# A change to a kernel

A Trainium2 kernel in raw Bass. Each change is traced through the code before it is run; then its result is given, and at the end why.

## The inputs

From the reference program:

~~~python
D_MODEL = 1024
BATCH = 1
SEQ = 1024
DEPTH = 1
CHUNK = 64
Q_BLOCK = 128
HEAD_DIM = 64
DA_HEADS = 4
DA_VDIM = 2 * HEAD_DIM
DA_QK_WIDTH = DA_HEADS * 2 * HEAD_DIM
DA_WIDTH = DA_HEADS * DA_VDIM
SB_HEADS = 8
SB_WIDTH = SB_HEADS * HEAD_DIM
MIX_WIDTH = DA_WIDTH + SB_WIDTH
IN_WIDTH = 2 * DA_QK_WIDTH + DA_WIDTH + 3 * SB_WIDTH
ROPE_THETA = 500000.0
ROPE_DIM = HEAD_DIM // 4
PEER_HEADS = 8
PEER_QDIM = 256
PEER_HALF = PEER_QDIM // 2
N_KEYS = 128
N_EXPERTS = N_KEYS * N_KEYS
PEER_TOPK = 16
PEER_TOKEN_BLOCK = 128
EPS = 1e-6
kernel_name = "hybrid_diffattn_stickbreaking_peer"
_drawn_inputs = setup_inputs
def setup_inputs(seed: int = 0) -> dict:
    key = jax.random.key(seed)
    ks = jax.random.split(key, 12)
    f32 = jnp.float32
    nrm = lambda k, shp, sc: jax.random.normal(k, shp, f32) * sc
    return {
        "x": nrm(ks[0], (BATCH, SEQ, D_MODEL), 1.0),
        "norm1_g": 1.0 + nrm(ks[1], (DEPTH, D_MODEL), 0.02),
        "w_in": nrm(ks[2], (DEPTH, D_MODEL, IN_WIDTH), D_MODEL ** -0.5),
        "da_qk_norm_g": 1.0 + nrm(ks[3], (DEPTH, 2, HEAD_DIM), 0.02),
        "da_lambda": nrm(ks[4], (DEPTH, 4, HEAD_DIM), 0.1),
        "da_subln_g": 1.0 + nrm(ks[5], (DEPTH, DA_VDIM), 0.02),
        "w_out": nrm(ks[6], (DEPTH, MIX_WIDTH, D_MODEL), MIX_WIDTH ** -0.5),
        "norm2_g": 1.0 + nrm(ks[7], (DEPTH, D_MODEL), 0.02),
        "peer_wq": nrm(ks[8], (DEPTH, D_MODEL, PEER_HEADS * PEER_QDIM), D_MODEL ** -0.5),
        "peer_keys": nrm(ks[9], (DEPTH, PEER_HEADS, 2, N_KEYS, PEER_HALF), PEER_HALF ** -0.5),
        "peer_u": nrm(ks[10], (DEPTH, N_EXPERTS, D_MODEL), D_MODEL ** -0.5),
        "peer_v": nrm(ks[11], (DEPTH, N_EXPERTS, D_MODEL), PEER_HEADS ** -0.5),
    }
def setup_inputs(seed=0):
    import zlib
    import numpy as np
    out = dict(_drawn_inputs(seed))
    spreads = {}
    factors = {'da_lambda': 126.824, 'da_subln_g': 2.898, 'norm2_g': 4.259}
    for name, (base, spread) in spreads.items():
        noise = np.random.default_rng([zlib.crc32(name.encode()), seed]).standard_normal(out[name].shape)
        drawn = base * np.exp(spread * noise) if base else spread * noise
        out[name] = __import__('jax').numpy.asarray(drawn.astype(out[name].dtype))
    for name, factor in factors.items():
        out[name] = (out[name] * factor).astype(out[name].dtype)
    return out
~~~

## The kernel

This version passes the check below. Parts that the changes do not touch are left out, as marked.

~~~python
import concourse.bass as bass
from concourse import mybir
from contextlib import ExitStack
F = mybir.dt.float32
R = mybir.dt.float32r
U32 = mybir.dt.uint32
ACT = mybir.ActivationFunctionType
ALU = mybir.AluOpType
AX = mybir.AxisListType
P = 128
T = 1024
D = 1024
C = D // P
TB = T // P
HALF = 512
PEER_HEADS = 8
# ... lines 17 to 23 stand in the diff
    G = 6
    ITEMS = 8
    HD = 64
    NH = HALF // HD
    ROT = HD // 4 // 2
    with ExitStack() as c:
        def sb(name, shape, dt=F):
            return c.enter_context(nc.sbuf_tensor(name, shape, dt))
        def sem(name):
            return c.enter_context(nc.semaphore(name))
# ... lines 34 to 86 left out
        def _(sp):
# ... lines 88 to 105 left out
            sp.dma_start(gain[:, :], norm_g_d.unsqueeze(0).to_broadcast([P, D])).then_inc(small_in, 16)
            sp.dma_start(qk_gain[:, :, :], qk_g_d.unsqueeze(0).to_broadcast([P, 2, HD])).then_inc(small_in, 16)
# ... lines 108 to 149 left out
        def _(act):
# ... lines 151 to 162 left out
            for tb in range(TB + 1):
                if tb < TB:
# ... lines 165 to 167 left out
                    act.activation(spare[:, :, :].rearrange("p a b -> p (a b)"), x[:, tb % 4], ACT.Square,
                                   accum_out=ss[:, tb:tb + 1]).then_inc(ss_ok, 1)
# ... lines 170 to 174 left out
            for g in range(G):
                for k in range(ITEMS):
# ... lines 177 to 183 left out
                    else:
                        slot = out_slot(stored)
                        act.wait_ge(pr_ok, n + 1)
                        act.activation(slot, pr_ps[:, n % 4], ACT.Copy,
                                       scale=HD ** -0.5 if g == 3 else 1.0).then_inc(st_ok, 1)
# ... lines 189 to 200 left out
        def _(dve):
# ... lines 202 to 219 left out
            for g in range(2):
# ... lines 221 to 228 left out
                flat = qk[:, g].rearrange("p b (h d) -> p (b h) d", d=HD)
# ... lines 230 to 297 left out
def route(nc, a_hi, a_lo, x_first, ident, x_d, w_out_d, norm_g_d, wq_d, keysT_d, h_d, score_d):
# ... lines 299 to 301 left out
    with ExitStack() as c:
        def sb(name, shape, dt=F):
            return c.enter_context(nc.sbuf_tensor(name, shape, dt))
        def sem(name):
            return c.enter_context(nc.semaphore(name))
# ... lines 307 to 310 left out
        xs = sb("xs", [P, 2, D])
# ... lines 312 to 328 left out
        added = sem("h_added")
# ... lines 330 to 344 left out
        def _(sp):
            def load_w(g):
                src = w_out_d[:, g * HALF:(g + 1) * HALF] if g < 2 else wq_d[:, (g - 2) * HALF:(g - 1) * HALF]
                if g:
                    sp.wait_ge(w_lo_ok, 4 * g)
                sp.dma_start(w_raw[:, :, :], src.rearrange("(c p) n -> p c n", p=P)).then_inc(w_in, 16)
            load_w(0)
            sp.dma_start(h[:, :, :], x_d.rearrange("(b p) n -> p b n", p=P)).then_inc(x_in, 16)
            sp.dma_start(gain[:, :], norm_g_d.unsqueeze(0).to_broadcast([P, D])).then_inc(small_in, 16)
# ... lines 354 to 356 left out
            for tb in range(TB):
                sp.wait_ge(added, TB + tb + 1)
# ... lines 359 to 373 left out
        def _(pool):
            pool.memset(neg_half[:, :], -0.5).then_inc(const_ok, 1)
            pool.wait_ge(const_ok, 1)
            def split_low(g):
                for part in range(4):
                    s = slice(2 * part, 2 * part + 2)
                    pool.wait_ge(w_hi_ok, g + 1)
                    pool.tensor_tensor(w_lo[:, g % 2, s], w_raw[:, s], w_hi[:, g % 2, s].bitcast(F),
                                       ALU.subtract).then_inc(w_lo_ok, 1)
# ... lines 383 to 393 left out
        def _(act):
            def split_high(g):
# ... lines 396 to 398 left out
                act.activation(w_hi[:, g % 2], w_raw[:, :, :], ACT.Copy).then_inc(w_hi_ok, 1)
            def squares(tb):
                act.wait_ge(added, TB + tb + 1)
                if tb >= 2:
                    act.wait_ge(tr_ok, tb - 1)
                act.activation(xs[:, tb % 2], h[:, tb], ACT.Square,
                               accum_out=ss[:, tb:tb + 1]).then_inc(ss_ok, 1)
            def take_block(tb):
                act.wait_ge(tr_ok, tb + 1)
                act.activation(a_hi[:, :, tb * P:(tb + 1) * P], tr_ps[:, :, :], ACT.Copy).then_inc(hi_ok, 1)
# ... lines 409 to 417 left out
            for n in range(SCORED):
# ... lines 419 to 421 left out
                act.activation(qT[:, n % 2], pr_ps[:, n % 4], ACT.Copy).then_inc(q_ok, 1)
# ... lines 423 to 425 left out
        def _(dve):
            def add(g, tb):
# ... lines 428 to 430 left out
                dve.tensor_tensor(h[:, tb, s], h[:, tb, s], pr_ps[:, n % 4], ALU.add).then_inc(added, 1)
            def mean(tb):
                dve.wait_ge(ss_ok, tb + 1)
                dve.tensor_scalar(ss[:, tb:tb + 1], ss[:, tb:tb + 1], 1.0 / D, EPS, ALU.mult,
# ... lines 435 to 441 stand in the diff
                dve.wait_ge(hi_ok, tb + 1)
                s = slice(tb * P, (tb + 1) * P)
                dve.tensor_tensor(a_lo[:, :, s], tr_ps[:, :, :], a_hi[:, :, s].bitcast(F),
                                  ALU.subtract).then_inc(lo_ok, 1)
            dve.wait_ge(x_in, 16)
            for tb in range(TB):
                add(0, tb)
# ... lines 449 to 463 left out
        def _(pe):
            def out_item(g, tb):
                n = ITEMS * g + tb
                if n >= 4:
                    pe.wait_ge(added, n - 3)
                rows = slice(tb * P, (tb + 1) * P)
                passes = [(a[:, ch, rows], w[:, g % 2, ch]) for ch in range(C)
# ... lines 471 to 473 left out
                last.then_inc(pr_ok, 1)
            def turn(tb):
                pe.wait_ge(xs_ok, tb + 1)
# ... lines 477 to 483 stand in the diff
                g, k = 2 + n // ITEMS, n % ITEMS
                if n >= 4:
                    pe.wait_ge(q_ok, n - 3)
                wide = slice((k % 2) * HALF, (k % 2) * HALF + HALF)
                cols = slice(k // 2 * P, k // 2 * P + P)
                passes = [(w[:, g % 2, ch, cols], a[:, ch, wide]) for ch in range(C)
# ... lines 490 to 517 left out
def hidden(nc, x_hi, x_lo, x_first, iota, iota16, ident, uT_d, u_d, score_d, hid_d, gate_d, pick_v, pick_act,
           blocks=TB):
    H = PEER_HEADS
    SLOTS = 16
    TOK = P // SLOTS
    BATCH = TOK // 2
    STAGE = 64
    PER = STAGE // TOK
# ... lines 526 to 537 stand in the diff
        stage = sb("stage", [P, 2, NK, STAGE])
        row_hot = sb("row_hot", [P, 2, BATCH, NK], R)
        col_hot = sb("col_hot", [P, 2, BATCH, NK])
        col_hi = sb("col_hi", [P, 2, BATCH, NK], R)
        col_lo = sb("col_lo", [P, 2, BATCH, NK], R)
        score = sb("score", [P, 2 * H, NK])
        cand = score.rearrange("p (h x) (y b) -> p h (x y) b", x=2, b=K)
        top = sb("top", [P, H, 2, K])
        top_ix = sb("top_ix", [P, H, 2, K], U32)
        top_ixf = sb("top_ixf", [P, H, 2, K])
# ... lines 548 to 554 stand in the diff
        row_t = sb("row_t", [P, P])
        col_t = sb("col_t", [P, P])
# ... lines 557 to 571 stand in the diff
        hid_ok = sem("hid_ok")
        hid_out = [sem("hid_out0"), sem("hid_out1")]
        col_ok = sem("col_ok")
        col_hi_ok = sem("col_hi_ok")
        col_lo_ok = sem("col_lo_ok")
        gate_mm = sem("gate_mm")
        gate_ok = sem("gate_ok")
        stage_out = [sem("stage_out0"), sem("stage_out1")]
        ranked = sem("ranked")
        looked = sem("looked")
# ... lines 582 to 727 stand in the diff
            def keys_first_values(tb):
                reached(score_in, 16 * (tb + 1))
                for h, half in streams:
                    last = dve.max(top[:, h, half, 0:8], score[:, 2 * h + half])
                last.then_inc(ranked, 1)
            def keys_first_indices(tb):
                reached(ranked, RANKS * tb + 1)
                for h, half in streams:
                    last = dve.max_index(top_ix[:, h, half, 0:8], top[:, h, half, 0:8], score[:, 2 * h + half])
# ... lines 737 to 753 left out
            def pair_sums(tb):
                reached(ranked, RANKS * tb + 5)
                dve.tensor_copy(top_ixf[:, :, :, :], top_ix[:, :, :, :])
                dve.tensor_tensor(cand[:, :, :, :], top[:, :, 0].unsqueeze(3).to_broadcast([P, H, K, K]),
                                  top[:, :, 1].unsqueeze(2).to_broadcast([P, H, K, K]),
                                  ALU.add).then_inc(ranked, 1)
# ... lines 760 to 776 left out
            def pairs_second(tb):
# ... lines 778 to 780 left out
                last.then_inc(tables, 1)
                dve.wait_ge(tables, TABLES * tb + 1)
                dve.tensor_tensor(share[:, :, :], best[:, :, :],
                                  best[:, :, 0:1].to_broadcast([P, H, K]), ALU.subtract).then_inc(ranked, 1)
# ... lines 785 to 792 left out
            def sum_shares(tb):
# ... lines 794 to 796 left out
                dve.tensor_reduce(total[:, 0], share[:, :, :], AX.X, ALU.add).then_inc(ranked, 1)
                dve.wait_ge(ranked, RANKS * tb + 13)
                dve.reciprocal(total[:, 1], total[:, 0]).then_inc(looked, 1)
                dve.wait_ge(looked, LOOKS * tb + 1)
                dve.tensor_tensor(share[:, :, :], share[:, :, :],
                                  total[:, 1].unsqueeze(2).to_broadcast([P, H, K]), ALU.mult)
            def look_up(tb, half):
                n = LOOKS * tb + 1 + 3 * half
                dve.wait_ge(looked, n)
                dve.tensor_tensor(cand[:, :, :, :], pick_partf[:, half].unsqueeze(3).to_broadcast([P, H, K, K]),
                                  iota16[:, :].unsqueeze(1).unsqueeze(1).to_broadcast([P, H, K, K]),
                                  ALU.is_equal).then_inc(looked, 1)
                dve.wait_ge(looked, n + 1)
                dve.tensor_tensor(cand[:, :, :, :], cand[:, :, :, :],
                                  top_ixf[:, :, half].unsqueeze(2).to_broadcast([P, H, K, K]),
                                  ALU.mult).then_inc(looked, 1)
# ... lines 813 to 823 stand in the diff
                dve.wait_ge(tables, TABLES * tb + 2)
                dve.tensor_tensor(g_lo[:, :], turn_ps[:, 2], g_hi[:, :].bitcast(F),
                                  ALU.subtract).then_inc(tables, 1)
                dve.wait_ge(tables, TABLES * tb + 3)
            def rank(tb, s):
# ... lines 829 to 853 left out
                    look_up(tb, 0)
                if s == 13:
# ... lines 856 to 902 stand in the diff
                pe.wait_ge(looked, LOOKS * (tb + 1))
# ... lines 904 to 943 stand in the diff
    HD = 64
    units = [(h, i) for h in range(HEADS_A) for i in range(TB)]
# ... lines 946 to 948 left out
    SCALE = HD ** -0.5
    LAMBDA_INIT = 0.8 - 0.6
    PER = 4
# ... lines 952 to 958 left out
    with ExitStack() as c:
        def sb(name, shape, dt=F):
            return c.enter_context(nc.sbuf_tensor(name, shape, dt))
        def sem(name):
            return c.enter_context(nc.semaphore(name))
# ... lines 964 to 1035 left out
        def _(sp):
# ... lines 1037 to 1042 left out
            sp.dma_start(lam[:, :, :], lam_d.unsqueeze(0).to_broadcast([P, 4, HD])).then_inc(small_in, 16)
            sp.dma_start(sub_g[:, :], sub_g_d.unsqueeze(0).to_broadcast([P, P])).then_inc(small_in, 16)
            load_pair(1)
            sp.dma_start(v[:, :, :], v_d.rearrange("(b p) n -> p b n", p=P)).then_inc(v_in, 16)
# ... lines 1047 to 1064 left out
        def _(act):
            def exps(u):
                h, i = units[u]
                for part in range(2):
# ... lines 1069 to 1072 left out
                    act.activation(prob[:, u % 3, part, 0:(i + 1) * P], s_ps[:, m % 2, 0:(i + 1) * P], ACT.Exp,
                                   scale=SCALE, bias=npeak[:, m % 4:m % 4 + 1],
                                   accum_out=zsum[:, u % 4, part:part + 1]).then_inc(p_ok, 1)
# ... lines 1076 to 1131 left out
        def _(dve):
# ... lines 1133 to 1238 left out
            def mix_low_b(k):
# ... lines 1240 to 1243 left out
                dve.tensor_tensor(mix_lo[rows, 4 + h // 2, s], o_half(k)[rows, :],
                                  mix_hi[rows, 4 + h // 2, s].bitcast(F), ALU.subtract).then_inc(lob_ok, 1)
# ... lines 1246 to 1253 left out
        def _(pe):
# ... lines 1255 to 1260 left out
            def scores_a(u):
                h, i = units[u]
                for part in range(2):
# ... lines 1264 to 1268 left out
                    scores(s_ps[:, m % 2], slice(part * HD, part * HD + HD), h % 2, i, mask_da).then_inc(s_ok, 1)
# ... lines 1270 to 1345 left out
                if n >= 2:
                    values_b(n - 2)
def weigh(nc, v_d, hid_d, gate_d, h_d, pick_v, pick_act, out_d):
# ... lines 1349 to 1355 stand in the diff
    with ExitStack() as c:
        def sb(name, shape, dt=F):
            return c.enter_context(nc.sbuf_tensor(name, shape, dt))
        def sem(name):
            return c.enter_context(nc.semaphore(name))
        acc = sb("acc", [P, TB, D])
        v_raw = sb("v_raw", [P, 2, J, D])
        v_hi = sb("v_hi", [P, 2, J, D], R)
        v_lo = sb("v_lo", [P, 2, J, D], R)
        act_in = sb("act_in", [P, 2, J, TD])
# ... lines 1366 to 1373 stand in the diff
        a_in = [sem("a_in0"), sem("a_in1")]
        gated = sem("gated")
        v_hi_ok = sem("v_hi_ok")
        v_lo_ok = sem("v_lo_ok")
        a_hi_ok = sem("act_hi_ok")
        a_lo_ok = sem("act_lo_ok")
        part_ok = sem("part_ok")
# ... lines 1381 to 1387 stand in the diff
        def _(sp):
            def load(p, s, first):
                g = 2 * p + s
                cols = bass.ds(J * g, J)
                if not first:
                    sp.wait_ge(a_lo_ok, g - 1)
                sp.dma_start(act_in[:, s], hid_d[cols].rearrange("j i t -> i j t")).then_inc(a_in[s], 16)
                sp.dma_start(gate_in[:, s], gate_d[:, :, cols, :].rearrange("q i j t -> i q j t"))\
                    .then_inc(a_in[s], 16)
                if not first:
                    sp.wait_ge(v_lo_ok, g - 1)
                sp.dma_start(v_raw[:, s], v_d[cols].rearrange("j i d -> i j d")).then_inc(v_in[s], 16)
            load(0, 0, True)
            load(0, 1, True)
            sp.dma_start(acc[:, :, :], h_d.rearrange("(b p) d -> p b d", p=P)).then_inc(h_in, 16)
# ... lines 1403 to 1413 stand in the diff
        def _(act):
            def high(p, s, first):
                g = 2 * p + s
                act.wait_ge(v_in[s], 16 * p + 16)
                if not first:
                    act.wait_ge(part_ok, DENSE * (g - 1))
                act.activation(v_hi[:, s], v_raw[:, s], ACT.Copy).then_inc(v_hi_ok, 1)
                act.wait_ge(gated, g + 1)
                act.activation(a_hi[:, s], act_in[:, s], ACT.Copy).then_inc(a_hi_ok, 1)
# ... lines 1423 to 1428 left out
        def _(pool):
            def low(p, s):
                g = 2 * p + s
                pool.wait_ge(pick_ok, g + 1)
                pool.wait_ge(v_hi_ok, g + 1)
                pool.tensor_tensor(v_lo[:, s], v_raw[:, s], v_hi[:, s].bitcast(F),
                                   ALU.subtract).then_inc(v_lo_ok, 1)
                pool.wait_ge(a_hi_ok, g + 1)
# ... lines 1437 to 1445 stand in the diff
        @block.vector
        def _(dve):
            def gates(p, s):
                dve.wait_ge(a_in[s], 32 * p + 32)
                a = act_in[:, s].rearrange("p j (q t) -> p j q t", t=STAGE)
                dve.tensor_tensor(a, a, gate_in[:, s].rearrange("p q j t -> p j q t"),
                                  ALU.mult).then_inc(gated, 1)
# ... lines 1453 to 1481 stand in the diff
            hand_out(0, 1)
            gates(0, 0)
            dve.wait_ge(h_in, 16)
            body(0, True, False)
            with dve.Fori(1, PAIRS - 1) as p:
                body(p, False, False)
            body(PAIRS - 1, False, True)
        @block.tensor
        def _(pe):
            def group(p, s, first):
# ... lines 1492 to 1494 left out
                for tb in range(DENSE):
                    if tb >= BANKS:
                        pe.wait_ge(added, DENSE * g + tb - BANKS + 1)
                    elif not first:
                        before = tb + BANKS if tb + BANKS < DENSE else tb
                        pe.wait_ge(added, DENSE * (g - 1) + before + 1)
# ... lines 1501 to 1513 left out
def load_constants(nc, pairs):
    with ExitStack() as c:
        const_in = c.enter_context(nc.semaphore("const_in"))
# ... lines 1517 to 1522 left out
def layer(nc, x, norm1_g, w_in, qk_norm_g, lam, subln_g, w_out, norm2_g, wq, keysT, uT, u, v, ident_d, iota_d,
          mask_da_d, mask_sb_d, cos_d, sin_d, out):
    def dram(name, shape):
        return nc.dram_tensor(name, shape, F, kind="Internal").ap()
    qT_d = dram("qT_d", [8, P, T])
    kT_d = dram("kT_d", [8, P, T])
    val_d = dram("val_d", [T, D])
    h_d = dram("h_d", [T, D])
    score_d = dram("score_d", [TB, P, 2 * PEER_HEADS * NK])
# ... lines 1532 to 1539 stand in the diff
            side_hi = sb("side_hi", [P, C, T], R)
            side_lo = sb("side_lo", [P, C, T], R)
            ident = sb("ident", [P, P])
            iota = sb("iota", [P, NK])
# ... lines 1544 to 1550 stand in the diff
        weigh(nc, v, hid_d, gate_d, h_d, pick_v, pick_act, out)
def kernel(x, norm1_g, w_in, da_qk_norm_g, da_lambda, da_subln_g, w_out, norm2_g, peer_wq, peer_keys,
           peer_u, peer_v):
# ... lines 1554 to 1593 left out
~~~

## The check

Each version is built for the chip and then run in the instruction-level simulator with its race detector on. The run must end, and the outputs must be finite and agree with the reference within bounds. A version can fail by a data race, a semaphore race, a deadlock, NaN or inf, wrong values, a read of memory that it has not written, or a refusal by the build. The simulator fills memory that was never written with NaN and refuses most reads of bytes that still belong to an earlier tile. The race detector takes semaphore waits and drains, with what follows from them, as order. Queue order serves between TensorE's matmuls and transposes, except in the row-tile case below; on another engine it does not order a compute instruction's write after an earlier compute instruction's read, whatever the distance. It also counts as data races, when nothing orders them, two engines on one PSUM bank and 32-partition quadrant, reads included; two matmuls from different row tiles of one tiling mode into one bank and quadrant; and two Pool instructions in which different Q7 cores both read or both write the same 16 partitions, the cores being counted from each operand's start partition. A wait on an engine's compute instruction covers its earlier compute instructions. Most reads of SBUF or PSUM bytes last written under another tensor's name are refused, padding included.

## Change 1, to the kernel above

~~~diff
--- before.py
+++ after.py
@@ -17,7 +17,8 @@
 K = 16
 NK = 128
 PICKS = PEER_HEADS * K
-TD = T - P
+GB = 2
+TD = T - GB * P
 LOW = -3.0e38
 EPS = 1e-6
 def project(nc, a_hi, a_lo, ident, cos_d, sin_d, x_d, norm_g_d, w_d, qk_g_d, qT_d, kT_d, v_d):
@@ -435,7 +436,7 @@
                                   ALU.add).then_inc(var_ok, 1)
             def scale(tb):
                 dve.wait_ge(rstd_ok, tb + 1)
-                dve.scalar_tensor_tensor(out=x_first[:, :] if tb == 0 else xs[:, tb % 2], in0=h[:, tb],
+                dve.scalar_tensor_tensor(out=x_first[:, tb] if tb < GB else xs[:, tb % 2], in0=h[:, tb],
                                          scalar=rstd[:, tb:tb + 1], in1=gain[:, :], op0=ALU.mult,
                                          op1=ALU.mult).then_inc(xs_ok, 1)
             def low(tb):
@@ -477,7 +478,7 @@
                 if tb >= 1:
                     pe.wait_ge(lo_ok, tb)
                 for ch in range(C):
-                    src = x_first if tb == 0 else xs[:, tb % 2]
+                    src = x_first[:, tb] if tb < GB else xs[:, tb % 2]
                     last = pe.transpose(tr_ps[:, ch], src[:, ch * P:(ch + 1) * P], ident[:, :])
                 last.then_inc(tr_ok, 1)
             def query_item(n):
@@ -526,12 +527,13 @@
     RANKS = 13
     LOOKS = 7
     W = TD // 2
+    NO_GATES = GB * SLOTS
     with ExitStack() as c:
         def sb(name, shape, dt=F):
             return c.enter_context(nc.sbuf_tensor(name, shape, dt))
         def sem(name):
             return c.enter_context(nc.semaphore(name))
-        u_raw = sb("u_raw", [P, 2, C, P])
+        u_raw = sb("u_raw", [P, C, P])
         u_hi = sb("u_hi", [P, 2, C, P], R)
         u_lo = sb("u_lo", [P, 2, C, P], R)
         hid = sb("hid", [P, 2, TD])
@@ -548,7 +550,7 @@
         best = sb("best", [P, H, K])
         pick = sb("pick", [P, H, K], U32)
         pick_part = sb("pick_part", [P, 2, H, K], U32)
-        pick_partf = sb("pick_partf", [P, 2, H, K])
+        pick_partf = top.rearrange("p h c k -> p c h k")
         expert = sb("expert", [P, 2, H, K])
         share = sb("share", [P, H, K])
         total = sb("total", [P, 2, H])
@@ -557,15 +559,15 @@
         g_hi = sb("g_hi", [P, P], R)
         g_lo = sb("g_lo", [P, P])
         tick = sb("tick", [P, 1])
-        pick_u = sb("pick_u", [P, PICKS], U32)
-        pick_share = sb("pick_share", [P, PICKS])
-        pick_now = sb("pick_now", [P, 2], U32)
-        found = sb("found", [P, 2, D])
+        pick_u = sb("pick_u", [P, GB, PICKS], U32)
+        pick_share = sb("pick_share", [P, GB, PICKS])
+        pick_now = sb("pick_now", [P, GB], U32)
+        found = sb("found", [P, GB, D])
         hid_ps = c.enter_context(nc.psum_tensor("hid_ps", [P, 2, 2, HALF], F))
         gate_ps = c.enter_context(nc.psum_tensor("gate_ps", [P, TOK, NK], F))
         turn_ps = c.enter_context(nc.psum_tensor("turn_ps", [P, 4, P], F))
         score_in = sem("score_in")
-        u_in = [sem("u_in0"), sem("u_in1")]
+        u_in = sem("u_in")
         u_hi_ok = sem("u_hi_ok")
         u_lo_ok = sem("u_lo_ok")
         hid_mm = sem("hid_mm")
@@ -582,146 +584,168 @@
         exped = sem("exped")
         turned = sem("turned")
         tables = sem("tables")
-        pick_ok = sem("pick_ok")
+        pick_ok = [sem("pick_ok0"), sem("pick_ok1")]
         found_in = [sem("found_in0"), sem("found_in1")]
-        dotted = sem("dotted")
+        dotted = [sem("dotted0"), sem("dotted1")]
         pick_gelu = sem("pick_gelu")
         block = c.enter_context(nc.Block())
         @block.sync
         def _(sp):
-            def load_u(j, s):
-                sp.dma_start(u_raw[:, s],
-                             uT_d[bass.ds(j, 1)].rearrange("o p c i -> p (o c) i")).then_inc(u_in[s], 16)
+            def load_u(j):
+                sp.dma_start(u_raw[:, :, :], uT_d[bass.ds(j, 1)].rearrange("o p c i -> p (o c) i"))\
+                    .then_inc(u_in, 16)
             def load_scores(tb):
                 sp.dma_start(score[:, :, :],
                              score_d[bass.ds(tb, 1)].rearrange("o t (h n) -> t (o h) n", n=NK))\
                     .then_inc(score_in, 16)
-            def body(tb, first, ahead, last):
+            def body(tb, first, second, ahead, last):
                 for s in range(SLOTS):
                     j = tb * SLOTS + s
                     if not (last and s >= SLOTS - 2):
-                        sp.wait_ge(u_lo_ok, j + 1)
-                        load_u(j + 2, s % 2)
-                    if first and s == 6:
+                        sp.wait_ge(u_lo_ok, j + 2)
+                        load_u(j + 2)
+                    if first and s == 7:
                         sp.wait_ge(looked, LOOKS)
                         load_scores(1)
-                    if s == (15 if first else 14) and ahead:
+                    if second and s == 1:
+                        sp.wait_ge(looked, LOOKS * 2)
+                        load_scores(2)
+                    if s == (15 if second else 14) and ahead and not first:
                         sp.wait_ge(looked, LOOKS * (tb + 2))
                         load_scores(tb + 2)
                     sp.wait_ge(hid_ok, j + 1)
                     sp.dma_start(hid_d[bass.ds(j, 1)].rearrange("o i t -> i (o t)"),
                                  hid[:, s % 2]).then_inc(hid_out[s % 2], 16)
-                    if not first and s % PER == PER - 1:
-                        sp.wait_ge(gate_ok, j - SLOTS + 1)
-                        sp.dma_start(gate_d[bass.ds(2 * tb - 2 + s // PER, 1)].rearrange("o i j t -> i (o j) t"),
+                    if not (first or second) and s % PER == PER - 1:
+                        sp.wait_ge(gate_ok, j - NO_GATES + 1)
+                        sp.dma_start(gate_d[bass.ds(2 * (tb - GB) + s // PER, 1)].rearrange("o i j t -> i (o j) t"),
                                      stage[:, s // PER]).then_inc(stage_out[s // PER], 16)
             load_scores(0)
-            load_u(0, 0)
-            load_u(1, 1)
-            body(0, True, True, False)
-            with sp.Fori(1, blocks - 2) as tb:
-                body(tb, False, True, False)
-            body(blocks - 2, False, False, False)
-            body(blocks - 1, False, False, True)
+            load_u(0)
+            sp.wait_ge(u_lo_ok, 1)
+            load_u(1)
+            body(0, True, False, True, False)
+            body(1, False, True, True, False)
+            with sp.Fori(2, blocks - 2) as tb:
+                body(tb, False, False, True, False)
+            body(blocks - 2, False, False, False, False)
+            body(blocks - 1, False, False, False, True)
             for s in range(2):
                 sp.wait_ge(hid_out[s], 16 * blocks * SLOTS // 2)
-                sp.wait_ge(stage_out[s], 16 * (blocks - 1))
+                sp.wait_ge(stage_out[s], 16 * (blocks - GB))
         @block.scalar
         def _(act):
             def exponents(tb):
                 act.wait_ge(ranked, RANKS * tb + 10)
                 act.activation(share[:, :, :], share[:, :, :], ACT.Exp).then_inc(exped, 1)
             def round_u(j, s, first):
-                act.wait_ge(u_in[s], 8 * (j - s) + 16)
+                act.wait_ge(u_in, 16 * (j + 1))
                 if not first:
                     act.wait_ge(hid_mm, j - 1)
-                act.activation(u_hi[:, s], u_raw[:, s], ACT.Copy).then_inc(u_hi_ok, 1)
-            def body(tb, first, second, last):
+                act.activation(u_hi[:, s], u_raw[:, :, :], ACT.Copy).then_inc(u_hi_ok, 1)
+            def col_high(j, s, first):
+                for b in range(2):
+                    act.wait_ge(col_ok, 2 * j + b + 1)
+                    if not first:
+                        act.wait_ge(gate_mm, j)
+                    for i in range(BATCH):
+                        t = s * TOK + BATCH * b + i
+                        last = act.activation(col_hi[:, b, i], col_hot[:, b, i], ACT.Copy,
+                                              scale=g_hi[:, t:t + 1].bitcast(F))
+                    last.then_inc(col_hi_ok, 1)
+            def body(tb, phase, last):
                 for s in range(SLOTS):
                     j = tb * SLOTS + s
                     if not (last and s == SLOTS - 1):
-                        round_u(j + 1, (s + 1) % 2, first and s == 0)
-                    if not (first and s < 2):
+                        round_u(j + 1, (s + 1) % 2, phase == 0 and s == 0)
+                    if phase == 0 and s == 6:
+                        exponents(0)
+                    if s == (14 if phase == 0 else 10) and not last:
+                        exponents(tb + 1)
+                    if phase >= GB:
+                        col_high(j - NO_GATES, s, phase == GB and s == 0)
+                    if not (phase == 0 and s < 2):
                         act.wait_ge(hid_out[s % 2], 8 * (j - s % 2))
                     act.wait_ge(hid_mm, j + 1)
                     act.activation(hid[:, s % 2].rearrange("p (h n) -> p h n", h=2),
                                    hid_ps[:, s % 2, :, 0:W], ACT.Gelu).then_inc(hid_ok, 1)
-                    if first and s == 5:
-                        exponents(0)
-                    if s == (13 if first else 10) and not last:
-                        exponents(tb + 1)
-                    if first:
+                    if phase < GB:
                         continue
-                    if not second and s % PER == 0:
-                        act.wait_ge(stage_out[s // PER], 16 * (tb - 1))
-                    act.wait_ge(gate_mm, j - SLOTS + 1)
+                    if phase > GB and s % PER == 0:
+                        act.wait_ge(stage_out[s // PER], 16 * (tb - GB))
+                    act.wait_ge(gate_mm, j - NO_GATES + 1)
                     t0 = (s % PER) * TOK
                     act.activation(stage[:, s // PER, :, t0:t0 + TOK].rearrange("p j t -> p t j"),
                                    gate_ps[:, :, :], ACT.Copy).then_inc(gate_ok, 1)
             round_u(0, 0, True)
-            body(0, True, False, False)
-            body(1, False, True, False)
-            with act.Fori(2, blocks - 1) as tb:
-                body(tb, False, False, False)
-            body(blocks - 1, False, False, True)
-            act.wait_ge(dotted, SLOTS * blocks)
-            act.activation(pick_act[:, :], pick_act[:, :], ACT.Gelu).then_inc(pick_gelu, 1)
+            for tb in range(GB + 1):
+                body(tb, tb, False)
+            with act.Fori(GB + 1, blocks - 1) as tb:
+                body(tb, GB + 1, False)
+            body(blocks - 1, GB + 1, True)
+            for g in range(GB):
+                act.wait_ge(dotted[g], PICKS)
+            act.activation(pick_act[:, :, :], pick_act[:, :, :], ACT.Gelu).then_inc(pick_gelu, 1)
         @block.gpsimd
         def _(pool):
-            def gather(s):
-                pool.indirect_dma_start(found[:, s % 2], None, u_d,
-                                        bass.IndirectOffsetOnAxis(ap=pick_now[:, s % 2:s % 2 + 1], axis=0))\
-                    .then_inc(found_in[s % 2], 16)
-            def body(tb, first, second):
+            def low_u(j, s):
+                pool.wait_ge(u_hi_ok, j + 1)
+                pool.tensor_tensor(u_lo[:, s % 2], u_raw[:, :, :], u_hi[:, s % 2].bitcast(F),
+                                   ALU.subtract).then_inc(u_lo_ok, 1)
+            def gather(g):
+                pool.indirect_dma_start(found[:, g], None, u_d,
+                                        bass.IndirectOffsetOnAxis(ap=pick_now[:, g:g + 1], axis=0))\
+                    .then_inc(found_in[g], 16)
+            def gathers(g, n, past):
+                for k in (n, n + 1):
+                    if 0 <= k < past:
+                        pool.wait_ge(pick_ok[g], k + 1)
+                        gather(g)
+            def body(tb, phase, last):
                 for s in range(SLOTS):
                     j = tb * SLOTS + s
-                    pool.wait_ge(u_hi_ok, j + 1)
-                    pool.tensor_tensor(u_lo[:, s % 2], u_raw[:, s % 2], u_hi[:, s % 2].bitcast(F),
-                                       ALU.subtract).then_inc(u_lo_ok, 1)
-                    if first:
-                        for n in (2 * (s - 7), 2 * (s - 7) + 1):
-                            if 0 <= n < SLOTS:
-                                pool.wait_ge(pick_ok, n + 1)
-                                gather(n)
-                        continue
-                    for b in range(2):
-                        t0 = s * TOK + BATCH * b
-                        pool.wait_ge(col_ok, 2 * (j - SLOTS) + b + 1)
-                        if not (second and s == 0):
-                            pool.wait_ge(gate_mm, j - SLOTS)
-                        if b == 1:
-                            pool.wait_ge(pick_ok, j + 1)
-                        pool.tensor_tensor(col_lo[:, b], col_hot[:, b],
-                                           g_lo[:, t0:t0 + BATCH].unsqueeze(2).to_broadcast([P, BATCH, NK]),
-                                           ALU.mult).then_inc(col_lo_ok, 1)
-                    gather(s)
-            body(0, True, False)
-            body(1, False, True)
-            with pool.Fori(2, blocks) as tb:
-                body(tb, False, False)
+                    if not (last and s == SLOTS - 1):
+                        low_u(j + 1, s + 1)
+                    if phase == 0:
+                        gathers(0, 2 * (s - 7), SLOTS)
+                    elif phase == 1:
+                        gathers(0, j, j + 1)
+                        gathers(1, 2 * s, NO_GATES)
+                    else:
+                        for b in range(2):
+                            t0 = s * TOK + BATCH * b
+                            pool.wait_ge(col_ok, 2 * (j - NO_GATES) + b + 1)
+                            if not (phase == GB and s == 0):
+                                pool.wait_ge(gate_mm, j - NO_GATES)
+                            pool.wait_ge(pick_ok[b], j + 1)
+                            pool.tensor_tensor(col_lo[:, b], col_hot[:, b],
+                                               g_lo[:, t0:t0 + BATCH].unsqueeze(2).to_broadcast([P, BATCH, NK]),
+                                               ALU.mult).then_inc(col_lo_ok, 1)
+                            gather(b)
+            low_u(0, 0)
+            for tb in range(GB + 1):
+                body(tb, tb, False)
+            with pool.Fori(GB + 1, blocks - 1) as tb:
+                body(tb, GB + 1, False)
+            body(blocks - 1, GB + 1, True)
         @block.vector
         def _(dve):
             streams = [(h, half) for h in range(H) for half in range(2)]
             wide = iota[:, :].unsqueeze(1).to_broadcast([P, BATCH, NK])
-            def one_hots(tb, s, second):
-                j = (tb - 1) * SLOTS + s
+            def one_hots(tb, s, first):
+                j = (tb - GB) * SLOTS + s
                 for b in range(2):
                     t0 = s * TOK + BATCH * b
-                    if not (second and s == 0):
+                    if not first:
                         dve.wait_ge(gate_mm, j)
                         dve.wait_ge(col_lo_ok, 2 * j - 1 + b)
+                        dve.wait_ge(col_hi_ok, 2 * j - 1 + b)
                     dve.tensor_tensor(row_hot[:, b], wide,
                                       row_t[:, t0:t0 + BATCH].unsqueeze(2).to_broadcast([P, BATCH, NK]),
                                       ALU.is_equal)
                     dve.tensor_tensor(col_hot[:, b], wide,
                                       col_t[:, t0:t0 + BATCH].unsqueeze(2).to_broadcast([P, BATCH, NK]),
                                       ALU.is_equal).then_inc(col_ok, 1)
-                for b in range(2):
-                    t0 = s * TOK + BATCH * b
-                    dve.wait_ge(col_ok, 2 * j + b + 1)
-                    dve.tensor_tensor(col_hi[:, b], col_hot[:, b],
-                                      g_hi[:, t0:t0 + BATCH].bitcast(F).unsqueeze(2)
-                                      .to_broadcast([P, BATCH, NK]), ALU.mult).then_inc(col_hi_ok, 1)
             def reached(semaphore, value):
                 dve.wait_ge(semaphore, value)
                 dve.memset(tick[:, :], 0.0)
@@ -813,11 +837,11 @@
                 dve.wait_ge(looked, n + 2)
                 dve.tensor_reduce(expert[:, half], cand[:, :, :, :], AX.X, ALU.add).then_inc(looked, 1)
             TABLES = 3
-            def read_tables(tb, second):
-                dve.wait_ge(turned, tb)
-                if not second:
-                    dve.wait_ge(col_hi_ok, 2 * SLOTS * (tb - 1))
-                    dve.wait_ge(col_lo_ok, 2 * SLOTS * (tb - 1))
+            def read_tables(tb, first):
+                dve.wait_ge(turned, tb - GB + 1)
+                if not first:
+                    dve.wait_ge(col_hi_ok, 2 * SLOTS * (tb - GB))
+                    dve.wait_ge(col_lo_ok, 2 * SLOTS * (tb - GB))
                 dve.tensor_copy(row_t[:, :], turn_ps[:, 0])
                 dve.tensor_copy(col_t[:, :], turn_ps[:, 1])
                 dve.tensor_copy(g_hi[:, :], turn_ps[:, 2]).then_inc(tables, 1)
@@ -856,47 +880,56 @@
                     look_up(tb, 1)
             def flat(t):
                 return t.rearrange("p h k -> p (h k)")
-            def keep_picks():
-                dve.wait_ge(looked, LOOKS)
-                dve.scalar_tensor_tensor(out=pick_u[:, :], in0=flat(expert[:, 0]), scalar=float(NK),
+            def keep_picks(g):
+                dve.wait_ge(looked, LOOKS * (g + 1))
+                dve.scalar_tensor_tensor(out=pick_u[:, g], in0=flat(expert[:, 0]), scalar=float(NK),
                                          in1=flat(expert[:, 1]), op0=ALU.mult, op1=ALU.add)
-                dve.scalar_tensor_tensor(out=pick_v[:, :], in0=flat(expert[:, 1]), scalar=float(NK),
+                dve.scalar_tensor_tensor(out=pick_v[:, g], in0=flat(expert[:, 1]), scalar=float(NK),
                                          in1=flat(expert[:, 0]), op0=ALU.mult, op1=ALU.add)
-                dve.tensor_copy(pick_share[:, :], flat(share[:, :, :])).then_inc(tables, 1)
-                dve.wait_ge(tables, 2)
-                for n in range(2):
-                    dve.tensor_copy(pick_now[:, n:n + 1], pick_u[:, n:n + 1]).then_inc(pick_ok, 1)
+                dve.tensor_copy(pick_share[:, g], flat(share[:, :, :])).then_inc(tables, 1)
+                dve.wait_ge(tables, TABLES * g + 2)
+                dve.tensor_copy(pick_now[:, g:g + 1], pick_u[:, g, 0:1]).then_inc(pick_ok[g], 1)
                 dve.memset(tick[:, :], 0.0).then_inc(tables, 1)
-                dve.wait_ge(tables, 3)
-            def dot(n, s, last):
-                dve.wait_ge(found_in[s % 2], 8 * (n - s % 2) + 16)
-                dve.scalar_tensor_tensor(out=found[:, s % 2], in0=found[:, s % 2], scalar=1.0, in1=x_first[:, :],
+                dve.wait_ge(tables, TABLES * g + 3)
+            def dot(g, n, last):
+                dve.wait_ge(found_in[g], 16 * (n + 1))
+                dve.scalar_tensor_tensor(out=found[:, g], in0=found[:, g], scalar=1.0, in1=x_first[:, g],
                                          op0=ALU.mult, op1=ALU.mult,
-                                         accum_out=pick_act[:, bass.ds(n, 1)]).then_inc(dotted, 1)
+                                         accum_out=pick_act[:, g, bass.ds(n, 1)]).then_inc(dotted[g], 1)
                 if not last:
-                    dve.wait_ge(dotted, n + 1)
-                    dve.tensor_copy(pick_now[:, s % 2:s % 2 + 1], pick_u[:, bass.ds(n + 2, 1)]).then_inc(pick_ok, 1)
-            def body(tb, first, second, last):
+                    dve.wait_ge(dotted[g], n + 1)
+                    dve.tensor_copy(pick_now[:, g:g + 1], pick_u[:, g, bass.ds(n + 1, 1)]).then_inc(pick_ok[g], 1)
+            def body(tb, phase, last):
                 for s in range(SLOTS):
-                    if not first:
-                        one_hots(tb, s, second)
-                    if not (first and s == 0):
-                        dot(tb * SLOTS + s - 1, s - 1, last and s == SLOTS - 1)
+                    j = tb * SLOTS + s
+                    if phase == 1 and s:
+                        dot(1, 2 * s - 1, False)
+                    if phase >= GB:
+                        one_hots(tb, s, phase == GB and s == 0)
+                    if not (phase == 0 and s == 0):
+                        dot(0, j - 1, False)
                     if not last:
                         rank(tb + 1, s)
-                if not last:
-                    read_tables(tb + 1, first)
+                    if phase == 1:
+                        dot(1, 2 * s, False)
+                    if phase >= GB:
+                        dot(1, j - 1, False)
+                if phase == 0:
+                    keep_picks(1)
+                elif not last:
+                    read_tables(tb + 1, phase == 1)
             for s in range(SLOTS):
                 rank(0, s)
-            keep_picks()
-            body(0, True, False, False)
-            body(1, False, True, False)
-            with dve.Fori(2, blocks - 1) as tb:
-                body(tb, False, False, False)
-            body(blocks - 1, False, False, True)
-            dot(blocks * SLOTS - 1, SLOTS - 1, True)
+            keep_picks(0)
+            for tb in range(GB + 1):
+                body(tb, tb, False)
+            with dve.Fori(GB + 1, blocks - 1) as tb:
+                body(tb, GB + 1, False)
+            body(blocks - 1, GB + 1, True)
+            for g in range(GB):
+                dot(g, PICKS - 1, True)
             dve.wait_ge(pick_gelu, 1)
-            dve.tensor_tensor(pick_act[:, :], pick_act[:, :], pick_share[:, :], ALU.mult)
+            dve.tensor_tensor(pick_act[:, :, :], pick_act[:, :, :], pick_share[:, :, :], ALU.mult)
         @block.tensor
         def _(pe):
             def turn(tb):
@@ -904,40 +937,40 @@
                 for n, src in enumerate((expert[:, 0], expert[:, 1], share[:, :, :])):
                     last = pe.transpose(turn_ps[:, n], src.rearrange("p h k -> p (h k)"), ident[:, :])
                 last.then_inc(turned, 1)
-            def body(tb, first, second, last):
+            def body(tb, phase, last):
                 for s in range(SLOTS):
                     j = tb * SLOTS + s
                     pe.wait_ge(u_lo_ok, j + 1)
-                    if not (first and s < 2):
+                    if not (phase == 0 and s < 2):
                         pe.wait_ge(hid_ok, j - 1)
                     n = 0
                     for ch in range(C):
                         for w, x in ((u_hi, x_hi), (u_hi, x_lo), (u_lo, x_hi)):
                             for half in range(2):
                                 mm = pe.matmul(hid_ps[:, s % 2, half, 0:W], w[:, s % 2, ch],
-                                               x[:, ch, P + half * W:P + (half + 1) * W],
+                                               x[:, ch, GB * P + half * W:GB * P + (half + 1) * W],
                                                start=n == 0, stop=n == 3 * C - 1)
                             n += 1
                     mm.then_inc(hid_mm, 1)
-                    if s == (15 if first else 14) and not last:
+                    if s == (15 if phase == 1 else 14) and phase and not last:
                         turn(tb + 1)
-                    if first:
+                    if phase < GB:
                         continue
-                    if not (second and s == 0):
-                        pe.wait_ge(gate_ok, j - SLOTS)
+                    if not (phase == GB and s == 0):
+                        pe.wait_ge(gate_ok, j - NO_GATES)
                     for t in range(TOK):
                         b, i = t // BATCH, t % BATCH
                         if i == 0:
-                            pe.wait_ge(col_hi_ok, 2 * (j - SLOTS) + b + 1)
-                            pe.wait_ge(col_lo_ok, 2 * (j - SLOTS) + b + 1)
+                            pe.wait_ge(col_hi_ok, 2 * (j - NO_GATES) + b + 1)
+                            pe.wait_ge(col_lo_ok, 2 * (j - NO_GATES) + b + 1)
                         pe.matmul(gate_ps[:, t], row_hot[:, b, i], col_hi[:, b, i], start=True, stop=False)
                         mm = pe.matmul(gate_ps[:, t], row_hot[:, b, i], col_lo[:, b, i], start=False, stop=True)
                     mm.then_inc(gate_mm, 1)
-            body(0, True, False, False)
-            body(1, False, True, False)
-            with pe.Fori(2, blocks - 1) as tb:
-                body(tb, False, False, False)
-            body(blocks - 1, False, False, True)
+            for tb in range(GB + 1):
+                body(tb, tb, False)
+            with pe.Fori(GB + 1, blocks - 1) as tb:
+                body(tb, GB + 1, False)
+            body(blocks - 1, GB + 1, True)
 def attend(nc, ident, mask_da_d, mask_sb_d, mix_hi, mix_lo, lam_d, sub_g_d, qT_d, kT_d, v_d):
     HEADS_A = 4
     HEADS_B = 8
@@ -1349,7 +1382,7 @@
     J = 2
     STAGE = 64
     GROUPS = NK // J
-    DENSE = TB - 1
+    DENSE = TB - GB
     PICK = PICKS // GROUPS
     PAIRS = GROUPS // 2
     BANKS = 4
@@ -1366,8 +1399,8 @@
         gate_in = sb("gate_in", [P, 2, TD // STAGE, J, STAGE])
         a_hi = sb("act_hi", [P, 2, J, TD], R)
         a_lo = sb("act_lo", [P, 2, J, TD], R)
-        pick_now = sb("pick_now4", [P, 2, PICK], U32)
-        found = sb("found4", [P, 2, PICK, D])
+        pick_now = sb("pick_now4", [P, 2, GB, PICK], U32)
+        found = sb("found4", [P, 2, GB, PICK, D])
         part = c.enter_context(nc.psum_tensor("part", [P, BANKS, D], F))
         h_in = sem("h_in")
         v_in = [sem("v_in0"), sem("v_in1")]
@@ -1381,7 +1414,7 @@
         added = sem("acc_added")
         pick_ok = sem("pick_ok4")
         found_in = [sem("found4_in0"), sem("found4_in1")]
-        picked = sem("picked")
+        picked = [sem("picked0"), sem("picked1")]
         out_ok = sem("out_ok")
         block = c.enter_context(nc.Block())
         @block.sync
@@ -1403,11 +1436,11 @@
             with sp.Fori(1, PAIRS) as p:
                 load(p, 0, False)
                 load(p, 1, False)
-            for tb in list(range(1, TB)) + [0]:
-                if tb:
-                    sp.wait_ge(added, DENSE * (GROUPS - 1) + tb)
+            for tb in list(range(GB, TB)) + list(range(GB)):
+                if tb >= GB:
+                    sp.wait_ge(added, DENSE * (GROUPS - 1) + tb - GB + 1)
                 else:
-                    sp.wait_ge(picked, PICKS)
+                    sp.wait_ge(picked[tb], PICKS)
                 sp.dma_start(out_d[tb * P:(tb + 1) * P, :], acc[:, tb]).then_inc(out_ok, 16)
             sp.wait_ge(out_ok, 16 * TB)
         @block.scalar
@@ -1437,9 +1470,10 @@
                 pool.tensor_tensor(a_lo[:, s], act_in[:, s], a_hi[:, s].bitcast(F),
                                    ALU.subtract).then_inc(a_lo_ok, 1)
                 for n in range(PICK):
-                    pool.indirect_dma_start(found[:, s, n], None, v_d.rearrange("j i d -> (j i) d"),
-                                            bass.IndirectOffsetOnAxis(ap=pick_now[:, s, n:n + 1], axis=0))\
-                        .then_inc(found_in[s], 16)
+                    for b in range(GB):
+                        pool.indirect_dma_start(found[:, s, b, n], None, v_d.rearrange("j i d -> (j i) d"),
+                                                bass.IndirectOffsetOnAxis(ap=pick_now[:, s, b, n:n + 1], axis=0))\
+                            .then_inc(found_in[s], 16)
             with pool.Fori(0, PAIRS) as p:
                 low(p, 0)
                 low(p, 1)
@@ -1453,29 +1487,33 @@
             def adds(g, first, last):
                 for n in range(first, last):
                     dve.wait_ge(part_ok, DENSE * g + n + 1)
-                    dve.tensor_tensor(acc[:, 1 + n], acc[:, 1 + n], part[:, n % BANKS], ALU.add).then_inc(added, 1)
+                    dve.tensor_tensor(acc[:, GB + n], acc[:, GB + n], part[:, n % BANKS], ALU.add).then_inc(added, 1)
             def add_pick(p, s, n, first):
                 k = PICK * (2 * p + s) + n
-                dve.wait_ge(found_in[s], 16 * PICK * (p + 1))
-                if not first:
-                    dve.wait_ge(picked, k)
-                dve.scalar_tensor_tensor(out=acc[:, 0], in0=found[:, s, n], scalar=pick_act[:, bass.ds(k, 1)],
-                                         in1=acc[:, 0], op0=ALU.mult, op1=ALU.add).then_inc(picked, 1)
+                dve.wait_ge(found_in[s], 16 * GB * PICK * (p + 1))
+                for b in range(GB):
+                    if not first:
+                        dve.wait_ge(picked[b], k)
+                    dve.scalar_tensor_tensor(out=acc[:, b], in0=found[:, s, b, n],
+                                             scalar=pick_act[:, b, bass.ds(k, 1)], in1=acc[:, b],
+                                             op0=ALU.mult, op1=ALU.add).then_inc(picked[b], 1)
             def hand_out(p, s):
                 if not (isinstance(p, int) and p == 0):
-                    dve.wait_ge(picked, PICK * (2 * p + s - 1))
-                dve.tensor_copy(pick_now[:, s], pick_v[:, bass.ds(PICK * (2 * p + s), PICK)]).then_inc(pick_ok, 1)
+                    for b in range(GB):
+                        dve.wait_ge(picked[b], PICK * (2 * p + s - 1))
+                dve.tensor_copy(pick_now[:, s], pick_v[:, :, bass.ds(PICK * (2 * p + s), PICK)])\
+                    .then_inc(pick_ok, 1)
             def body(p, first, last):
                 for s in range(2):
                     g = 2 * p + s
                     adds(g, 0, 2)
                     if not (last and s == 1):
                         gates(p + s, 1 - s)
-                    adds(g, 2, 4)
+                    adds(g, 2, 3)
                     add_pick(p, s, 0, first and s == 0)
-                    adds(g, 4, 6)
+                    adds(g, 3, 5)
                     add_pick(p, s, 1, False)
-                    adds(g, 6, DENSE)
+                    adds(g, 5, DENSE)
                     if not last:
                         hand_out(p + 1, s)
             hand_out(0, 0)
@@ -1532,8 +1570,8 @@
     hid_d = dram("hid_d", [NK, P, TD])
     gate_d = dram("gate_d", [TD // 64, P, NK, 64])
     with ExitStack() as outer:
-        pick_v = outer.enter_context(nc.sbuf_tensor("pick_v", [P, PICKS], U32))
-        pick_act = outer.enter_context(nc.sbuf_tensor("pick_act", [P, PICKS], F))
+        pick_v = outer.enter_context(nc.sbuf_tensor("pick_v", [P, GB, PICKS], U32))
+        pick_act = outer.enter_context(nc.sbuf_tensor("pick_act", [P, GB, PICKS], F))
         with ExitStack() as c:
             def sb(name, shape, dt=F):
                 return c.enter_context(nc.sbuf_tensor(name, shape, dt))
@@ -1544,7 +1582,7 @@
             load_constants(nc, [(ident, ident_d), (iota, iota_d)])
             project(nc, side_hi, side_lo, ident, cos_d, sin_d, x, norm1_g, w_in, qk_norm_g, qT_d, kT_d, val_d)
             attend(nc, ident, mask_da_d, mask_sb_d, side_hi, side_lo, lam, subln_g, qT_d, kT_d, val_d)
-            x_first = sb("x_first", [P, D])
+            x_first = sb("x_first", [P, GB, D])
             route(nc, side_hi, side_lo, x_first, ident, x, w_out, norm2_g, wq, keysT, h_d, score_d)
             hidden(nc, side_hi, side_lo, x_first, iota, iota[:, 0:K], ident, uT, u, score_d, hid_d, gate_d,
                    pick_v, pick_act)
~~~

### Trace

1. Hunks in order.
 - `TD = T - GB * P`: TD goes from 896 to 768.
 - `route`: `x_first` is indexed by `tb` for blocks 0 and 1, in `scale` and `turn`.
 - `hidden`, buffers: `u_raw` becomes one slot; `pick_partf` aliases `top`; `pick_u`, `pick_share`, `pick_now` and `found` are indexed by block; `u_in` becomes one semaphore; `pick_ok` and `dotted` become pairs.
 - `hidden`, SP: `load_u` waits `u_lo_ok` at `j + 2`; the loads of `score` move; gate stores start at block 2.
 - `hidden`, ACT: takes over `col_hi` (`col_high`); `exponents` moves.
 - `hidden`, Pool: `low_u` runs one item ahead; two gather streams.
 - `hidden`, DVE: two `dot` streams; `keep_picks(1)`.
 - `hidden`, PE: gates start at block 2.
 - `weigh`: DENSE = 6, two picked blocks, `picked` becomes a pair.
 - `layer`: `pick_v`, `pick_act` and `x_first` gain the GB dimension.

2. Single `u_raw`. Can load j+2 overwrite bytes still being read? `load_u(j + 2)` follows `sp.wait_ge(u_lo_ok, j + 2)`, so `low_u(j+1)` is complete. That subtraction waited on `u_hi_ok` at j+2, so ACT's read is complete too. Loads follow one another fully, so `u_in` at 16*(j+1) counts whole transfers. The slot of `u_hi` is freed by `hid_mm` at j-1 (matmuls 0..j-2). This holds.

3. The `tables` count. Block 0: `pairs_second` gives 1, `keep_picks(0)` gives 2 and 3. Block 1: 4, then `TABLES * g + 2` = 5, and 6. Block 2: 7, then `read_tables(2)` gives 8 and 9. `turned` is waited at tb-GB+1 = 1 for tb=2, and PE's first turn is `turn(2)` in body 1. The counts agree.

4. `col_high` on ACT. Its scale is a [P,1] column `g_hi[:, t:t + 1]`; ScalarE accepts a per-partition pointer scale. `g_hi` precedes `col_hot` on DVE, and `col_ok` is waited. Overwrites of `col_hot` wait for `col_hi_ok` at 2j-1+b, exactly the earlier item's half b. Overwrites of `col_hi` wait for `gate_mm` at j. `read_tables(3)` waits for 32 of each, all of block 2's. Closed.

5. Body 0: the score load and the gathers. `load_scores(1)` stands at SP s=7, after `u_lo_ok` at 9, which is `low_u(8)`, the first operation of Pool slot 7. Pool's gather 0 and gather 1 come after it. Gather 1 needs `dot(0,0)` in DVE slot 1, after `rank(1,0)`. So even if `rank(1,0)` waits for scores 1, SP can issue the load first. `looked` at 7 comes from `rank(0, s)`, with `exponents(0)` in ACT slot 6, before that. No cycle here.

6. `exponents(1)` in ACT slot 14. It is preceded by `round_u(15)`, which needs `load_u(15)`, hence `low_u(14)` in Pool slot 13, hence gather 11 in slot 12, hence `dot(0,10)` in DVE slot 11. DVE must therefore not stall on `exped` before slot 11's dot. The body of `rank` is left out (829-853). holds 25 lines, the last being the test over `look_up(tb, 0)`, so 24 lines are left for the stages before it. The printed and spaced helpers (first values, first indices, three in 738-753, `pair_sums`, three in 760-776, `pairs_second`, two in 785-792, `sum_shares`) come to thirteen, which leaves eleven lines for the tests of the stages. With `look_up(tb, 1)` under `s == 13`, that likely places these eleven stages within s=0..11: `keys_first_values` at 0 and `sum_shares` at 11. This is a reconstruction. On it, the dot of slot 11 precedes the stall, so the cycle does not close.

7. Body 1: does the score load also come early enough? The operations around j=16 and 17 are these.
 - SP s=0: `wait u_lo_ok 18`, `load_u(18)`, hidden store. SP s=1: `sp.wait_ge(u_lo_ok, j + 2)` with j=17, that is 19, then `load_u(19)`, and only then `if second and s == 1: ... load_scores(2)`.
 - The 19th increment of `u_lo_ok` is `low_u(18)`, since `low_u(0)` runs first and slot j runs `low_u(j+1)`. It is the first operation of Pool slot 17.
 - Pool slot 16 (s=0) comes before it: `low_u(17)`, `gathers(0, 16, 17)`, `gathers(1, 0, 32)`. The last issues k=0 and k=1.
 - k=0 waits `pick_ok[1]` at 1, met by `keep_picks(1)`. k=1 waits `pick_ok[1]` at 2, incremented only by the copy at the end of `dot(1, 0)`.
 - DVE slot 16: `dot(0, 15)`, `rank(2, 0)`, then `if phase == 1: dot(1, 2 * s)`, i.e. `dot(1, 0)`.
 - `rank(2, 0)`, if it holds `keys_first_values(2)`, starts with `reached(score_in, 48)`. Scores 0 and 1 give 32; the third load is SP's `load_scores(2)`.

8. Can that ring open anywhere? DVE at `score_in` 48 waits for SP. SP at `u_lo_ok` 19 waits for Pool's `low_u(18)`. Pool, in order, waits at `pick_ok[1]` 2 for `dot(1,0)`. DVE reaches that only after `rank(2,0)`. No other instruction increments `score_in` or `pick_ok[1]`; `not first` removes the former load of scores 2 from body 0, where `s == 15` issued it. In step 5 the corresponding load comes after a `low_u` that precedes the blocking gather; here the `low_u` is one slot past it. The ring depends on no timing. It depends only on stage 0 of `rank` being `keys_first_values`, which the line count supports. Were that stage at s=1, `dot(1,0)` would come first and the ring would open.

9. Remaining gather streams. Stream 0: gather j waits `pick_ok[0]` at j+1, given by `dot(0, j-1)` earlier in the same DVE slot. Stream 1 in block 1: dots 0..30, then `dot(1,31)` in slot 32. The last dots are 127 in both. `found` is overwritten only after `dotted`. Consistent.

10. `pick_partf` over `top`. The index parts are written after `pair_sums` has read `top`, with `ranked` between. The next `keys_first_values` follows a score load that waited for `looked`. The name of the tensor is still `top`, so reads are not foreign.

11. `weigh`. PE's bank reuse: tb=0,1 wait for adds 4,5 of the former group, and tb=2,3 for 2,3. DVE runs adds 0-1, 2, 3-4, 5, six in all. `found_in[s]` counts 16*GB*PICK = 64 a pair, and two blocks times two picks are issued. The output waits for block 2 at DENSE*63+1. `hand_out` copies [P,2,2] to [P,2,2]. Sound.

12. Weighing. Space shrinks by 4 KiB in `u_raw` and grows by small tables, so no refusal is expected. Orders and counts hold elsewhere. The one fault is the late `load_scores(2)` in body 1: SP, Pool and DVE are forecast to wait on each other at j=16 and 17 on every schedule. The doubt left is the unprinted stage order of `rank`.

Verdict before the run: it deadlocks (chance of passing: 12 in 100).

### Result

The version deadlocked.

~~~text
DeadlockException: Deadlock detected!
simulate(): machine quiescent with 17 timeline(s) still parked — deadlock:
  core 0 I-10396: parked on SemWait { wait: SyncWait { sync_type: semaphore, id: 214, ant_name: Some("pick_ok1"), wait_mode: sem_ge_imm, wait_value: Some(2), wait_reg: None }, receive_overhead_ns: 8 }
  core 0 I-11960: parked on SemWait { wait: SyncWait { sync_type: semaphore, id: 193, ant_name: Some("score_in"), wait_mode: sem_ge_imm, wait_value: Some(48), wait_reg: None }, receive_overhead_ns: 7 }
  core 0 I-14893: parked on SemWait { wait: SyncWait { sync_type: semaphore, id: 196, ant_name: Some("u_lo_ok"), wait_mode: sem_ge_imm, wait_value: Some(19), wait_reg: None }, receive_overhead_ns: 12 }
[cut]
~~~

## Trying a fix

Steps 7 and 8 found this ring: `score_in` 48 is DVE's wait in block 2's first ranking, `u_lo_ok` 19 SP's wait at j=17, and `pick_ok1` 2 Pool's wait for gather 1. The repair must issue `load_scores(2)` before SP's wait for 19. The list is cut.

~~~diff
--- before.py
+++ after.py
@@ -608,5 +608,5 @@
                         sp.wait_ge(looked, LOOKS)
                         load_scores(1)
-                    if second and s == 1:
+                    if second and s == 0:
                         sp.wait_ge(looked, LOOKS * 2)
                         load_scores(2)
~~~

At s=0 SP waits for `u_lo_ok` 18, from `low_u(17)`, which precedes Pool's blocking gather. `looked` 14 comes from block 1's ranking in body 0, and it frees `score`. The load of scores 3 at s=15 needs only `low_u(32)`, first in Pool slot 31. Counts and space stay as they were. The remaining risk is a race or wrong value in the parts that the deadlock kept from running: gates from block 2 on, and `weigh`. Chance of passing: 82 in 100.

The patched version passed the check.

The run confirms that issuing `load_scores(2)` at s=0 cures the fault; the patched version was not run on a chip. It gives up no part of the change. "Must" is too strong: `dot(1, 2 * s)` placed ahead of `rank(tb + 1, s)` would also open the ring, untested. "Needs only `low_u(32)`" is false: `sp.wait_ge(looked, LOOKS * (tb + 2))` also asks for 21.

## Why change 1 failed

Each engine runs its own stream in order, so a load must not stand behind a wait that needs the load's data. That rule comes from the code. The kernel before the change loaded scores 2 in body 0, under `s == (15 if first else 14) and ahead`, with no second gather stream. The Trainium skill's page on debugging hangs lists unsatisfiable waits as a cause, so a chip would hang too.

The trace in hindsight. The forecast of a deadlock was right, and steps 7 and 8 decided it. Step 12 is false in "grows by small tables": `x_first` gains 4 KiB (1024 floats), as much as `u_raw` gives up, and `found4` in `weigh` goes from 16 to 32 KiB; the build still found room. Steps 6, 8 and 12 rested on left-out lines, guessing the stage order of `rank`. Step 10 rested on left-out lines as well, since the writes of `pick_partf` are not printed. The park of `score_in` with `pick_ok1` unmet bears out that `keys_first_values(2)` comes before `dot(1, 0)`. The trace named no second fault, and the patched version showed none.

To carry over. When a change moves a load behind a wait, or adds or moves a wait in any engine's stream, list for each engine what stands before the instruction that meets each wait, and follow it until it ends or returns to the start, especially in the first trip of a new phase.
